# Normalizes each 4096-element row to zero mean and unit variance

A Trainium2 kernel in Tile, and a series of changes to it. Each change is traced through the code, then its result is given.

The input is viewed as 128 tiles of 128 partitions by four rows of 4096 elements, and three SBUF buffers `X[0]` to `X[2]` rotate over them. The sync queue loads and stores tiles. The Vector engine scales each row by 1/d in place while summing it, and the Scalar engine squares the centred rows into a PSUM scratch tile with an accumulated sum and takes the square root. The Vector engine then forms `rstd` and `nbias` and normalizes the rows, leaving the first `Q` columns of the last row of each tile or half to the Scalar engine. The first and last tiles are handled in halves, tiles 2 to 124 in a loop of 41 rounds, and hand-placed semaphores, cleared by `take`, order everything.

## The reference

~~~python
import numpy as np
def setup_inputs():
    batch = 256
    channels = 256
    length = 4096
    return {
        "x": np.random.randn(batch, channels, length).astype(np.float32),
        "eps": np.float32(1e-5),
    }
def reference(x: np.ndarray, eps: np.float32) -> np.ndarray:
    mean = np.mean(x, axis=2, keepdims=True)
    var = np.var(x, axis=2, keepdims=True)
    return ((x - mean) / np.sqrt(var + eps)).astype(np.float32)
import numpy as _np_drawn
_drawn = setup_inputs
def setup_inputs():
    _np_drawn.random.seed(60284312)
    return _drawn()
~~~

## The kernel

This version passes the check below.

~~~python
from contextlib import ExitStack
import concourse.bass as bass
import concourse.tile as tile
from concourse import bass_utils, mybir
from concourse._compat import with_exitstack
@with_exitstack
def kernel_body(
    ctx: ExitStack,
    tc: tile.TileContext,
    x: bass.AP,
    eps: bass.AP,
    out: bass.AP,
):
    nc = tc.nc
    fp32 = mybir.dt.float32
    AX = mybir.AxisListType
    AF = mybir.ActivationFunctionType
    ALU = mybir.AluOpType
    P = 128
    K = 4
    BUFS = 3
    Q = 3072
    x_flat = x.flatten_outer_dims()
    out_flat = out.flatten_outer_dims()
    n, d = x_flat.shape
    assert n % (P * K) == 0 and d & (d - 1) == 0
    ntiles = n // (P * K)
    x_t = x_flat.rearrange("(t p k) d -> t p k d", p=P, k=K)
    out_t = out_flat.rearrange("(t p k) d -> t p k d", p=P, k=K)
    assert ntiles == 128
    half = K // 2
    pool = ctx.enter_context(tc.tile_pool(name="pool", bufs=1))
    psum = ctx.enter_context(tc.tile_pool(name="psum", bufs=1, space=bass.MemoryType.PSUM))
    eps_tile = pool.tile([P, 1], fp32)
    junk = psum.tile([P, d], fp32)
    X = [pool.tile([P, K, d], fp32, name=f"x{s}") for s in range(BUFS)]
    mean, ss, std, rstd, nbias = (
        [pool.tile([P, K], fp32, name=f"{name}{s}") for s in range(BUFS)]
        for name in ("mean", "ss", "std", "rstd", "nbias")
    )
    loaded = [nc.alloc_semaphore(f"loaded{s}") for s in range(BUFS + 1)]
    stored = [nc.alloc_semaphore(f"stored{s}") for s in range(BUFS + 1)]
    own_v = nc.alloc_semaphore("own_v")
    own_a = nc.alloc_semaphore("own_a")
    means = nc.alloc_semaphore("means")
    stds = nc.alloc_semaphore("stds")
    scaled = nc.alloc_semaphore("scaled")
    done = [nc.alloc_semaphore(f"done{s}") for s in range(BUFS + 1)]
    ready = nc.alloc_semaphore("ready")
    def take(engine, sem, count):
        engine.wait_ge(sem, count)
        engine.sem_clear(sem)
    V, A, S = nc.vector, nc.scalar, nc.sync
    def vector_tile(s, r0=0, k=K, ld=None, dn=None):
        x = X[s]
        ld = loaded[s] if ld is None else ld
        dn = done[s] if dn is None else dn
        own = 0
        def mine(instruction):
            nonlocal own
            own += 1
            return instruction.then_inc(own_v, 1)
        if ld:
            take(V, ld, 16)
        for r in range(r0, r0 + k):
            V.tensor_scalar(
                out=x[:, r, :], in0=x[:, r, :], scalar1=1.0 / d, scalar2=None, op0=ALU.mult, op1=ALU.add,
                accum_out=mean[s][:, r : r + 1],
            ).then_inc(means, 1)
        for b in range(r0, r0 + k, 2):
            c = slice(b, b + 2)
            final = b == r0 + k - 2
            if final:
                take(V, stds, (b - r0) // 2 + 1)
            else:
                V.wait_ge(stds, (b - r0) // 2 + 1)
            mine(V.reciprocal(out=rstd[s][:, c], in_=std[s][:, c]))
            V.wait_ge(own_v, own)
            mine(V.scalar_tensor_tensor(
                out=nbias[s][:, c], in0=mean[s][:, c], scalar=-1.0 / d, in1=rstd[s][:, c], op0=ALU.mult, op1=ALU.mult
            ))
            if final:
                take(V, own_v, own)
            else:
                V.wait_ge(own_v, own)
            if final:
                V.sem_inc(scaled, 1)
            for r in range(b, b + 2):
                c = slice(r, r + 1)
                f = slice(Q, d) if r == r0 + k - 1 else slice(0, d)
                V.tensor_scalar(
                    out=x[:, r, f], in0=x[:, r, f], scalar1=rstd[s][:, c], scalar2=nbias[s][:, c],
                    op0=ALU.mult, op1=ALU.add,
                ).then_inc(dn, 1)
    def scalar_tile(s, r0=0, k=K, ld=None, dn=None):
        x = X[s]
        dn = done[s] if dn is None else dn
        last = r0 + k - 1
        own = 0
        def mine(instruction):
            nonlocal own
            own += 1
            return instruction.then_inc(own_a, 1)
        for r in range(r0, last + 1):
            c = slice(r, r + 1)
            if own:
                A.wait_ge(own_a, own)
            if r == last:
                take(A, means, k)
            else:
                A.wait_ge(means, r - r0 + 1)
            mine(A.activation(
                out=junk, in_=x[:, r, :], func=AF.Square, bias=mean[s][:, c], scale=-float(d), accum_out=ss[s][:, c]
            ))
            if (r - r0) % 2:
                c = slice(r - 1, r + 1)
                if r == last:
                    take(A, own_a, own)
                else:
                    A.wait_ge(own_a, own)
                A.activation(
                    out=std[s][:, c], in_=ss[s][:, c], func=AF.Sqrt, bias=eps_tile, scale=1.0 / d**3
                ).then_inc(stds, 1)
        c = slice(last, last + 1)
        take(A, scaled, 1)
        A.activation(
            out=x[:, last, :Q], in_=x[:, last, :Q], func=AF.Identity, bias=nbias[s][:, c], scale=rstd[s][:, c]
        ).then_inc(dn, 1)
    def rows_of(ap, t):
        if isinstance(t, int):
            return ap[t]
        first, period, count, i = t
        ap = ap[first : first + period * (count - 1) + 1 : period]
        return ap[bass.ds(i, 1)].rearrange("o p k d -> p (o k) d")
    def store(s, t):
        take(S, done[s], K + 1)
        S.dma_start(out=rows_of(out_t, t), in_=X[s][:, :, :]).then_inc(stored[s], 16)
    def load(s, t, wait=True):
        if wait:
            take(S, stored[s], 16)
        S.dma_start(out=X[s][:, :, :], in_=rows_of(x_t, t)).then_inc(loaded[s], 16)
    def half_of(h):
        return slice(h * half, (h + 1) * half)
    def second(sems, s, h):
        return sems[BUFS] if h else sems[s]
    def store_half(s, t, h):
        r = half_of(h)
        take(S, second(done, s, h), half + 1)
        S.dma_start(out=out_t[t][:, r, :], in_=X[s][:, r, :]).then_inc(second(stored, s, h), 16)
    def halves(tile_fn, s, first):
        for h in range(2):
            ld = second(loaded, s, h) if first or h == 0 else False
            tile_fn(s, h * half, half, ld, second(done, s, h))
    last = ntiles - 1
    rounds = (ntiles - 5) // BUFS
    L0 = 2
    with tc.tile_critical():
        with nc.Block() as block:
            @block.sync
            def _(sync):
                for h in range(2):
                    r = half_of(h)
                    S.dma_start(out=X[0][:, r, :], in_=x_t[0][:, r, :]).then_inc(second(loaded, 0, h), 16)
                load(1, 1, wait=False)
                store_half(0, 0, 0)
                store_half(0, 0, 1)
                load(2, 2, wait=False)
                store(1, 1)
                take(S, stored[BUFS], 16)
                load(0, 3)
                with S.Fori(0, rounds) as i:
                    for t in range(L0, L0 + BUFS):
                        store(t % BUFS, (t, BUFS, rounds, i))
                        load((t + 2) % BUFS, (t + 2, BUFS, rounds, i))
                load(last % BUFS, last)
                store((last - 2) % BUFS, last - 2)
                store((last - 1) % BUFS, last - 1)
                store_half(last % BUFS, last, 0)
                store_half(last % BUFS, last, 1)
                for s in ((last - 2) % BUFS, (last - 1) % BUFS, last % BUFS, BUFS):
                    take(S, stored[s], 16)
            @block.vector
            def _(vector):
                V.memset(eps_tile, eps / d**2).then_inc(ready, 1)
                halves(vector_tile, 0, True)
                vector_tile(1)
                with V.Fori(0, rounds) as i:
                    for j in range(BUFS):
                        vector_tile((L0 + j) % BUFS)
                vector_tile((last - 2) % BUFS)
                vector_tile((last - 1) % BUFS)
                halves(vector_tile, last % BUFS, False)
            @block.scalar
            def _(scalar):
                take(A, ready, 1)
                halves(scalar_tile, 0, True)
                scalar_tile(1)
                with A.Fori(0, rounds) as i:
                    for j in range(BUFS):
                        scalar_tile((L0 + j) % BUFS)
                scalar_tile((last - 2) % BUFS)
                scalar_tile((last - 1) % BUFS)
                halves(scalar_tile, last % BUFS, False)
_INS = ['x', 'eps']
_OUTS = [((256, 256, 4096), 'float32')]
_NUMBERS = {'eps': 9.999999747378752e-06}
def kernel(**inputs):
    import numpy as _np
    import concourse.bacc as _bacc
    import concourse.tile as _tile
    from concourse import mybir as _mybir
    from concourse.bass_utils import run_bass_kernel_spmd as _run
    nc = _bacc.Bacc("TRN2", target_bir_lowering=False, num_devices=1)
    arrays, args = {}, []
    for name in _INS:
        if name in _NUMBERS:
            args.append(_NUMBERS[name])
            continue
        a = _np.ascontiguousarray(inputs[name])
        if a.dtype.kind in "iu":
            a = a.astype(_np.int64)
        arrays[f"in_{name}_dram"] = a
        args.append(nc.dram_tensor(f"in_{name}_dram", a.shape, _mybir.dt.from_np(a.dtype), kind="ExternalInput").ap())
    for i, (shape, dtype) in enumerate(_OUTS):
        dt = _mybir.dt.from_np(_np.dtype(dtype))
        args.append(nc.dram_tensor(f"out_{i}_dram", shape, dt, kind="ExternalOutput").ap())
    with _tile.TileContext(nc) as tc:
        kernel_body(tc, *args)
    r = _run(nc, [arrays], core_ids=[0])
    got = tuple(r.results[0][f"out_{i}_dram"] for i in range(len(_OUTS)))
    return got[0]
~~~

## The check

Each version is built for the chip and then run in the instruction-level simulator with its race detector on. The run must end, and the outputs must be finite and agree with the reference within bounds. A version can fail by a data race (a PSUM bank conflict among them), a semaphore race, a deadlock, NaN or inf, wrong values, a read of memory that it has not written, or a refusal by the build. The simulator fills memory that was never written with NaN and refuses most reads of bytes that still belong to an earlier tile. Tile gives a tile its slot at its first write; tiles of one tag take their slots in the order in which the code first writes them, while other ready work may be reordered; a deadlock over slots is found when the kernel is built.

## Change 1, to the kernel above

~~~diff
--- before.py
+++ after.py
@@ -19,11 +19,11 @@
     P = 128
     K = 4
     BUFS = 3
-    Q = 3072
+    C = 64
     x_flat = x.flatten_outer_dims()
     out_flat = out.flatten_outer_dims()
     n, d = x_flat.shape
-    assert n % (P * K) == 0 and d & (d - 1) == 0
+    assert n % (P * K) == 0 and d % C == 0
     ntiles = n // (P * K)
     x_t = x_flat.rearrange("(t p k) d -> t p k d", p=P, k=K)
     out_t = out_flat.rearrange("(t p k) d -> t p k d", p=P, k=K)
@@ -34,9 +34,10 @@
     eps_tile = pool.tile([P, 1], fp32)
     junk = psum.tile([P, d], fp32)
     X = [pool.tile([P, K, d], fp32, name=f"x{s}") for s in range(BUFS)]
-    mean, ss, std, rstd, nbias = (
+    part = [pool.tile([P, K, C], fp32, name=f"part{s}") for s in range(BUFS)]
+    nsum, nmean, ss, std, rstd, nbias = (
         [pool.tile([P, K], fp32, name=f"{name}{s}") for s in range(BUFS)]
-        for name in ("mean", "ss", "std", "rstd", "nbias")
+        for name in ("nsum", "nmean", "ss", "std", "rstd", "nbias")
     )
     loaded = [nc.alloc_semaphore(f"loaded{s}") for s in range(BUFS + 1)]
     stored = [nc.alloc_semaphore(f"stored{s}") for s in range(BUFS + 1)]
@@ -63,68 +64,59 @@
         if ld:
             take(V, ld, 16)
         for r in range(r0, r0 + k):
-            V.tensor_scalar(
-                out=x[:, r, :], in0=x[:, r, :], scalar1=1.0 / d, scalar2=None, op0=ALU.mult, op1=ALU.add,
-                accum_out=mean[s][:, r : r + 1],
-            ).then_inc(means, 1)
-        for b in range(r0, r0 + k, 2):
-            c = slice(b, b + 2)
-            final = b == r0 + k - 2
-            if final:
-                take(V, stds, (b - r0) // 2 + 1)
+            c = slice(r, r + 1)
+            row = x[:, r, :].rearrange("p (c f) -> p c f", c=C)
+            mine(V.tensor_reduce(out=part[s][:, r, :], in_=row, axis=AX.X, op=ALU.add))
+            V.wait_ge(own_v, own)
+            mine(V.tensor_reduce(out=nsum[s][:, c], in_=part[s][:, r, :], axis=AX.X, op=ALU.add, negate=True))
+            V.wait_ge(own_v, own)
+            V.tensor_scalar_mul(out=nmean[s][:, c], in0=nsum[s][:, c], scalar1=1.0 / d).then_inc(means, 1)
+        last = r0 + k - 1
+        for i, c in enumerate((slice(r0, last), slice(last, last + 1))):
+            if i == 0:
+                V.wait_ge(stds, 1)
             else:
-                V.wait_ge(stds, (b - r0) // 2 + 1)
+                take(V, stds, 2)
             mine(V.reciprocal(out=rstd[s][:, c], in_=std[s][:, c]))
             V.wait_ge(own_v, own)
-            mine(V.scalar_tensor_tensor(
-                out=nbias[s][:, c], in0=mean[s][:, c], scalar=-1.0 / d, in1=rstd[s][:, c], op0=ALU.mult, op1=ALU.mult
-            ))
-            if final:
+            mine(V.tensor_mul(out=nbias[s][:, c], in0=nmean[s][:, c], in1=rstd[s][:, c]))
+            if i == 0:
+                V.wait_ge(own_v, own)
+                V.sem_inc(scaled, 1)
+            else:
                 take(V, own_v, own)
-            else:
-                V.wait_ge(own_v, own)
-            if final:
-                V.sem_inc(scaled, 1)
-            for r in range(b, b + 2):
+            for r in range(r0, last - 1) if i == 0 else (last,):
                 c = slice(r, r + 1)
-                f = slice(Q, d) if r == r0 + k - 1 else slice(0, d)
                 V.tensor_scalar(
-                    out=x[:, r, f], in0=x[:, r, f], scalar1=rstd[s][:, c], scalar2=nbias[s][:, c],
+                    out=x[:, r, :], in0=x[:, r, :], scalar1=rstd[s][:, c], scalar2=nbias[s][:, c],
                     op0=ALU.mult, op1=ALU.add,
                 ).then_inc(dn, 1)
     def scalar_tile(s, r0=0, k=K, ld=None, dn=None):
         x = X[s]
         dn = done[s] if dn is None else dn
         last = r0 + k - 1
-        own = 0
-        def mine(instruction):
-            nonlocal own
-            own += 1
-            return instruction.then_inc(own_a, 1)
-        for r in range(r0, last + 1):
+        for r in range(r0, r0 + k):
             c = slice(r, r + 1)
-            if own:
-                A.wait_ge(own_a, own)
             if r == last:
+                A.wait_ge(own_a, k - 1)
+                A.activation(
+                    out=std[s][:, r0:last], in_=ss[s][:, r0:last], func=AF.Sqrt, bias=eps_tile, scale=1.0 / d
+                ).then_inc(stds, 1)
                 take(A, means, k)
             else:
+                if r > r0:
+                    A.wait_ge(own_a, r - r0)
                 A.wait_ge(means, r - r0 + 1)
-            mine(A.activation(
-                out=junk, in_=x[:, r, :], func=AF.Square, bias=mean[s][:, c], scale=-float(d), accum_out=ss[s][:, c]
-            ))
-            if (r - r0) % 2:
-                c = slice(r - 1, r + 1)
-                if r == last:
-                    take(A, own_a, own)
-                else:
-                    A.wait_ge(own_a, own)
-                A.activation(
-                    out=std[s][:, c], in_=ss[s][:, c], func=AF.Sqrt, bias=eps_tile, scale=1.0 / d**3
-                ).then_inc(stds, 1)
+            A.activation(
+                out=junk, in_=x[:, r, :], func=AF.Square, bias=nmean[s][:, c], scale=1.0, accum_out=ss[s][:, c]
+            ).then_inc(own_a, 1)
+        take(A, own_a, k)
         c = slice(last, last + 1)
+        A.activation(out=std[s][:, c], in_=ss[s][:, c], func=AF.Sqrt, bias=eps_tile, scale=1.0 / d).then_inc(stds, 1)
+        c = slice(last - 1, last)
         take(A, scaled, 1)
         A.activation(
-            out=x[:, last, :Q], in_=x[:, last, :Q], func=AF.Identity, bias=nbias[s][:, c], scale=rstd[s][:, c]
+            out=x[:, last - 1, :], in_=x[:, last - 1, :], func=AF.Identity, bias=nbias[s][:, c], scale=rstd[s][:, c]
         ).then_inc(dn, 1)
     def rows_of(ap, t):
         if isinstance(t, int):
@@ -133,7 +125,7 @@
         ap = ap[first : first + period * (count - 1) + 1 : period]
         return ap[bass.ds(i, 1)].rearrange("o p k d -> p (o k) d")
     def store(s, t):
-        take(S, done[s], K + 1)
+        take(S, done[s], K)
         S.dma_start(out=rows_of(out_t, t), in_=X[s][:, :, :]).then_inc(stored[s], 16)
     def load(s, t, wait=True):
         if wait:
@@ -145,7 +137,7 @@
         return sems[BUFS] if h else sems[s]
     def store_half(s, t, h):
         r = half_of(h)
-        take(S, second(done, s, h), half + 1)
+        take(S, second(done, s, h), half)
         S.dma_start(out=out_t[t][:, r, :], in_=X[s][:, r, :]).then_inc(second(stored, s, h), 16)
     def halves(tile_fn, s, first):
         for h in range(2):
@@ -181,7 +173,7 @@
                     take(S, stored[s], 16)
             @block.vector
             def _(vector):
-                V.memset(eps_tile, eps / d**2).then_inc(ready, 1)
+                V.memset(eps_tile, eps).then_inc(ready, 1)
                 halves(vector_tile, 0, True)
                 vector_tile(1)
                 with V.Fori(0, rounds) as i:
~~~

The mean now comes from two `tensor_reduce` passes, one over unscaled `x` and one over its partial sums, rows are finished in groups of k-1 and one, and the Scalar engine normalizes the whole of row `last - 1`. Two things are to be checked: whether the waits on `own_a`, `stds` and `scaled` cover every column read for both values of `k`, and whether the increments of each `done` semaphore add up to what `store` and `store_half` await.

Each Square adds 1 to `own_a`. `A.wait_ge(own_a, k - 1)`, 3 for k = 4 and 1 for k = 2, stands before the Sqrt over `r0:last`, and `take(A, own_a, k)` before the Sqrt of column `last`. The two Sqrt results raise `stds` to 1 and 2, awaited before the matching reciprocals. Each Square follows a wait on `means`, so `nmean` of the same columns is written before `tensor_mul`. `V.sem_inc(scaled, 1)` follows `V.wait_ge(own_v, own)` behind the group's `nbias`, and column `last - 1` belongs to that group, so Identity reads written columns. The next call's `stds` needs new `means`, which the Vector engine sends after its clear. The waits cover every column.

The Vector engine normalizes `range(r0, last - 1)` and `last`: 2 + 1 rows for k = 4, 0 + 1 for k = 2. The Scalar engine adds row `last - 1`. The sums 4 and 2 equal `take(S, done[s], K)` and the `half` awaited in `store_half`, so each store follows all its rows.

Verdict: it passes the check.

Result: the version passed the check.

## Change 2, to the kernel above

~~~diff
--- before.py
+++ after.py
@@ -47,21 +47,21 @@
     scaled = nc.alloc_semaphore("scaled")
     done = [nc.alloc_semaphore(f"done{s}") for s in range(BUFS + 1)]
     ready = nc.alloc_semaphore("ready")
+    landed = nc.alloc_semaphore("landed")
     def take(engine, sem, count):
         engine.wait_ge(sem, count)
         engine.sem_clear(sem)
-    V, A, S = nc.vector, nc.scalar, nc.sync
+    V, A, S = nc.vector, nc.scalar, nc.gpsimd
     def vector_tile(s, r0=0, k=K, ld=None, dn=None):
         x = X[s]
-        ld = loaded[s] if ld is None else ld
         dn = done[s] if dn is None else dn
         own = 0
         def mine(instruction):
             nonlocal own
             own += 1
             return instruction.then_inc(own_v, 1)
-        if ld:
-            take(V, ld, 16)
+        if ld is not False:
+            take(V, landed, 1)
         for r in range(r0, r0 + k):
             V.tensor_scalar(
                 out=x[:, r, :], in0=x[:, r, :], scalar1=1.0 / d, scalar2=None, op0=ALU.mult, op1=ALU.add,
@@ -126,27 +126,28 @@
         A.activation(
             out=x[:, last, :Q], in_=x[:, last, :Q], func=AF.Identity, bias=nbias[s][:, c], scale=rstd[s][:, c]
         ).then_inc(dn, 1)
-    def rows_of(ap, t):
-        if isinstance(t, int):
-            return ap[t]
-        first, period, count, i = t
-        ap = ap[first : first + period * (count - 1) + 1 : period]
-        return ap[bass.ds(i, 1)].rearrange("o p k d -> p (o k) d")
-    def store(s, t):
-        take(S, done[s], K + 1)
-        S.dma_start(out=rows_of(out_t, t), in_=X[s][:, :, :]).then_inc(stored[s], 16)
-    def load(s, t, wait=True):
-        if wait:
-            take(S, stored[s], 16)
-        S.dma_start(out=X[s][:, :, :], in_=rows_of(x_t, t)).then_inc(loaded[s], 16)
+    due = {}
+    def transfer(out, in_, sem):
+        due[sem.name] = due.get(sem.name, 0) + 16
+        S.dma_start(out=out, in_=in_).then_inc(sem, 16)
+    def wait(sem):
+        S.wait_ge(sem, due[sem.name])
     def half_of(h):
         return slice(h * half, (h + 1) * half)
     def second(sems, s, h):
         return sems[BUFS] if h else sems[s]
-    def store_half(s, t, h):
-        r = half_of(h)
-        take(S, second(done, s, h), half + 1)
-        S.dma_start(out=out_t[t][:, r, :], in_=X[s][:, r, :]).then_inc(second(stored, s, h), 16)
+    def load(t, h=None):
+        s = t % BUFS
+        r = slice(0, K) if h is None else half_of(h)
+        transfer(X[s][:, r, :], x_t[t][:, r, :], second(loaded, s, h))
+    def store(t, h=None):
+        s = t % BUFS
+        r = slice(0, K) if h is None else half_of(h)
+        take(S, second(done, s, h), (K if h is None else half) + 1)
+        transfer(out_t[t][:, r, :], X[s][:, r, :], second(stored, s, h))
+    def tell(t, h=None):
+        wait(second(loaded, t % BUFS, h))
+        S.sem_inc(landed, 1)
     def halves(tile_fn, s, first):
         for h in range(2):
             ld = second(loaded, s, h) if first or h == 0 else False
@@ -156,29 +157,30 @@
     L0 = 2
     with tc.tile_critical():
         with nc.Block() as block:
-            @block.sync
-            def _(sync):
-                for h in range(2):
-                    r = half_of(h)
-                    S.dma_start(out=X[0][:, r, :], in_=x_t[0][:, r, :]).then_inc(second(loaded, 0, h), 16)
-                load(1, 1, wait=False)
-                store_half(0, 0, 0)
-                store_half(0, 0, 1)
-                load(2, 2, wait=False)
-                store(1, 1)
-                take(S, stored[BUFS], 16)
-                load(0, 3)
-                with S.Fori(0, rounds) as i:
-                    for t in range(L0, L0 + BUFS):
-                        store(t % BUFS, (t, BUFS, rounds, i))
-                        load((t + 2) % BUFS, (t + 2, BUFS, rounds, i))
-                load(last % BUFS, last)
-                store((last - 2) % BUFS, last - 2)
-                store((last - 1) % BUFS, last - 1)
-                store_half(last % BUFS, last, 0)
-                store_half(last % BUFS, last, 1)
-                for s in ((last - 2) % BUFS, (last - 1) % BUFS, last % BUFS, BUFS):
-                    take(S, stored[s], 16)
+            @block.gpsimd
+            def _(gpsimd):
+                load(0, 0)
+                load(0, 1)
+                load(1)
+                load(2)
+                tell(0, 0)
+                tell(0, 1)
+                store(0, 0)
+                store(0, 1)
+                tell(1)
+                for t in range(1, ntiles - 2):
+                    store(t)
+                    wait(stored[(t - 1) % BUFS])
+                    if t == 1:
+                        wait(stored[BUFS])
+                    load(t + 2)
+                    tell(t + 1)
+                store(last - 1)
+                tell(last)
+                store(last, 0)
+                store(last, 1)
+                for s in range(BUFS + 1):
+                    wait(stored[s])
             @block.vector
             def _(vector):
                 V.memset(eps_tile, eps / d**2).then_inc(ready, 1)
~~~

Transfers move to an unrolled gpsimd stream that waits on cumulative counts in `due` and reports arrivals to the Vector engine through one semaphore, `landed`. Two things are to be checked: whether each increment of `landed` by `tell` is consumed by its own `take` before the next one arrives, and whether each `load` into a reused buffer follows completion of every store from that buffer.

`tell(0, 0)` and `tell(0, 1)` follow each other in the gpsimd stream. Between their two `S.sem_inc(landed, 1)` stands only the wait on `loaded[BUFS]`, which a DMA raises. In the two `vector_tile` calls that `halves` makes for tile 0 the Vector engine runs `take(V, landed, 1)` twice, each a wait for 1 and then a clear. Nothing orders gpsimd's second increment after the first clear. If it lands ahead of that clear it is wiped out; the second `take` then waits on, while `tell(1)` sits behind `store(0, 1)`, which needs 3 on `done[BUFS]`, none of which comes before that `take` passes. This is a race on `landed`, harmful on a chip too. From `tell(1)` on, each increment follows a `take` of `done` that the Vector engine feeds after its previous clear.

`load(t + 2)` refills slot `(t - 1) % BUFS` after `wait(stored[(t - 1) % BUFS])`, which awaits every 16 issued on that semaphore; at `t == 1` it awaits `stored[BUFS]` too. Buffer reuse is ordered, but the first two arrivals are not.

Verdict: it fails with a semaphore race.

Result: the version failed with a semaphore race.

~~~text
SemaphoreRace: Pool (I-93) increments semaphore 118:landed from 0 to 1 but is not ordered after DVE (I-997), which cleared it: on hardware the increment may land before that and be discarded.
~~~

## Change 3, on top of change 1

~~~diff
--- before.py
+++ after.py
@@ -71,8 +71,7 @@
             mine(V.tensor_reduce(out=nsum[s][:, c], in_=part[s][:, r, :], axis=AX.X, op=ALU.add, negate=True))
             V.wait_ge(own_v, own)
             V.tensor_scalar_mul(out=nmean[s][:, c], in0=nsum[s][:, c], scalar1=1.0 / d).then_inc(means, 1)
-        last = r0 + k - 1
-        for i, c in enumerate((slice(r0, last), slice(last, last + 1))):
+        for i, c in enumerate((slice(0, k - 1), slice(k - 1, k))):
             if i == 0:
                 V.wait_ge(stds, 1)
             else:
@@ -85,7 +84,7 @@
                 V.sem_inc(scaled, 1)
             else:
                 take(V, own_v, own)
-            for r in range(r0, last - 1) if i == 0 else (last,):
+            for r in range(0, k - 2) if i == 0 else (k - 1,):
                 c = slice(r, r + 1)
                 V.tensor_scalar(
                     out=x[:, r, :], in0=x[:, r, :], scalar1=rstd[s][:, c], scalar2=nbias[s][:, c],
~~~

The normalization part of `vector_tile` now indexes its column groups and rows from 0 and `k` instead of from `r0` and `last`. Two things are to be checked: whether the rows of `x` it normalizes are those of the current call for every `r0` that `halves` passes, and whether the `rstd` and `nbias` columns that `scalar_tile` reads have been written by then.

`halves` calls `vector_tile` for tile 0 with `r0` = 0 and then 2, `k` = 2 both times. In the second call the groups are columns 0:1 and 1:2, `range(0, k - 2)` is empty, and the one row normalized is `k - 1` = 1. That row belongs to the first half: it is normalized a second time, with no wait on `stored[0]` although `store_half(0, 0, 0)` reads it, and row 3 is left as loaded.

In the same call `scalar_tile` has `last` = 3 and runs Identity on row 2 with `nbias[s][:, c]` and `rstd[s][:, c]` at column 2. The two Vector calls so far wrote columns 0 and 1 of `nbias[0]`, and its next writer is tile 3. `scaled` is raised after the group 0:1, so the wait passes over an unwritten column.

No wait orders this read against the rewrite of row 1, but it has less in front of it: after the second `stds` increment the Scalar engine has only `take(A, scaled, 1)` before Identity, while the Vector engine still has a reciprocal, a `tensor_mul` and two waits on `own_v`. Column 2 of `nbias[0]` is read unwritten.

Verdict: it reads memory that it has not written, or goes out of bounds.

Result: the version read memory that it had not written, or went out of bounds.

~~~text
RuntimeError: Attempt to read data for sbuf tensor nbias0_84 (id: 28) accessed memory that's uninitialized
~~~

## Change 4, on top of change 1

~~~diff
--- before.py
+++ after.py
@@ -61,9 +61,8 @@
             nonlocal own
             own += 1
             return instruction.then_inc(own_v, 1)
-        if ld:
-            take(V, ld, 16)
-        for r in range(r0, r0 + k):
+        take(V, loaded[s], 16)
+        for r in range(k):
             c = slice(r, r + 1)
             row = x[:, r, :].rearrange("p (c f) -> p c f", c=C)
             mine(V.tensor_reduce(out=part[s][:, r, :], in_=row, axis=AX.X, op=ALU.add))
~~~

`vector_tile` now always takes `loaded[s]` and computes its sums and means over rows 0 to k-1, without regard to `ld` and `r0`. Two things are to be checked: whether every call made through `halves` has a load that brings `loaded[s]` to 16, and whether the `nmean` columns written in each call are the ones that `scalar_tile` and the later `tensor_mul` read.

The two half loads of tile 0 add 16 to `loaded[0]` and 16 to `loaded[BUFS]`. The first `vector_tile` call that `halves` makes takes `loaded[0]` and clears it. The second call has `s` = 0 again, so it executes `take(V, loaded[s], 16)` on a semaphore at 0, while the 16 on `loaded[BUFS]` is awaited by nobody.

The next increment of `loaded[0]` is `load(0, 3)` in the sync stream, behind `store_half(0, 0, 1)`. That store takes `done[BUFS]` at 2: one from the Vector engine's row 3 and one from the Scalar engine's row 2, both in the second call. The Scalar engine waits there for `means` to reach 1, which the Vector engine raises only past its `take`. Vector waits for sync, sync for Scalar and Vector, Scalar for Vector: a closed circle.

The columns are wrong as well. `range(k)` would write `nmean` columns 0 and 1 again, while `scalar_tile` reads 2 and 3 as bias. The `take` precedes those reductions, so the circle stops the kernel first.

Verdict: it deadlocks.

Result: the version deadlocked.

~~~text
DeadlockException: Deadlock detected!
simulate(): machine quiescent with 8 timeline(s) still parked — deadlock:
  Core 0: DVE waits for SP, SP waits for ACT, ACT waits for DVE.
  The program has branches, so an instruction said to be still to come may never run.
  Core 0: DVE is stuck at I-188 (ISA, kernel.py:53): loaded0 (Sem100) is 0 and must be >= 16. SP I-109 (DMACopy, kernel.py:132) would add 16, but comes 7 instructions after I-99, where SP is stuck; 1 more instruction would add to it.
  Core 0: SP is stuck at I-99 (ISA, kernel.py:53): done3 (Sem116) is 0 and must be >= 2. ACT I-529 (Activation, kernel.py:117) would add 1, but comes 7 instructions after I-518, where ACT is stuck; 3 more instructions would add to it.
[cut]
~~~
